# A change to a kernel

A Trainium2 kernel in raw Bass. Each change is traced through the code before it is run; then its result is given, and at the end why.

## The inputs

From the reference program:

~~~python
D_MODEL = 1024
BATCH = 1
SEQ = 512
DEPTH = 2
N_MIXERS = 2
SB_HEADS = 16
SB_HEAD_DIM = D_MODEL // SB_HEADS
Q_BLOCK = 128
D_RNN = (D_MODEL * 5) // 4
LRU_BLOCKS = 10
LRU_BLOCK_W = D_RNN // LRU_BLOCKS
CONV_W = 4
LRU_C = 8.0
D_FF = ((8 * D_MODEL // 3 + 127) // 128) * 128
N_SUB = 3
MACARON_W = 0.5
EPS = 1e-6
N_SB_LAYERS = (DEPTH + 1) // 2
N_LRU_LAYERS = DEPTH // 2
HEAD_DIM = 64
ROPE_THETA = 10000.0
RMS_EPS = 1e-6
N_BRANCH = 3
A_HEADS = 6
A_WIDTH = A_HEADS * HEAD_DIM
A_BLOCK = 256
A_TOPK = 3
A_QCHUNK = 32
B_HEADS = 6
B_WIDTH = B_HEADS * HEAD_DIM
B_KV_DIM = HEAD_DIM
B_TOPK = 256
B_IDX_HEADS = 4
B_IDX_DIM = HEAD_DIM
B_QCHUNK = 128
C_GROUPS = ((128, 1), (512, 4), (2048, 16))
C_SLOTS = 4
C_HEADS = C_SLOTS * len(C_GROUPS)
C_WIDTH = C_SLOTS * HEAD_DIM
C_BLOCK = 128
IN_WIDTH = sum(IN_SPLITS)
IN_OFFSETS = tuple(int(o) for o in np.cumsum(IN_SPLITS)[:-1])
_drawn_inputs = setup_inputs
def setup_inputs(seed=0):
    out = dict(first_inputs(seed))
    for name, value in second_inputs(seed + 1).items():
        if name != "x":
            out[name + "_2"] = value
    return out
def setup_inputs(seed=0):
    import zlib
    import numpy as np
    out = dict(_drawn_inputs(seed))
    spreads = {}
    factors = {'lru_b_r': 5.628, 'norm_g_2': 5.272, 'final_norm_g_2': 2.808}
    for name, (base, spread) in spreads.items():
        noise = np.random.default_rng([zlib.crc32(name.encode()), seed]).standard_normal(out[name].shape)
        drawn = base * np.exp(spread * noise) if base else spread * noise
        out[name] = jnp.asarray(drawn.astype(out[name].dtype))
    for name, factor in factors.items():
        out[name] = (out[name] * factor).astype(out[name].dtype)
    return out
~~~

## The kernel

This version passes the check below. Parts that the changes do not touch are left out, as marked.

~~~python
from contextlib import ExitStack
import numpy as np
import concourse.bass as bass
from concourse import mybir
F32 = mybir.dt.float32
F32R = mybir.dt.float32r
ALU = mybir.AluOpType
ACT = mybir.ActivationFunctionType
AX = mybir.AxisListType
P = 128
MASKED = -1.0e30
NOT_CAUSAL = -3.0e38
# ... lines 13 to 19 left out
class Line:
    def __init__(self, engine, steps):
        self.engine, self.steps, self.count, self.passed, self.newest = engine, steps, {}, {}, (None, 0)
    def up(self, sem, *step, by=1):
        n = self.count[id(sem)] = self.count.get(id(sem), 0) + by
        self.newest = (sem, n)
        if step:
            self.steps[step] = (sem, n)
        return sem, by
    def mark(self, *step):
        self.steps[step] = self.newest
    def wait_ge(self, sem, value):
        if value > self.passed.get(id(sem), 0):
            self.passed[id(sem)] = value
            self.engine.wait_ge(sem, value)
def build(nc, t, out):
    S, D = t["x"].shape[1:]
    KD = D // P
    NT = S // P
    FF = t["ffn_w_down"].shape[2]
    RNN = t["lru_w_out"].shape[1]
    NB = RNN // P
# ... lines 42 to 45 left out
    EPS = 1e-6
    HT = NT // 2
# ... lines 48 to 51 left out
    with ExitStack() as ctx:
        def sb(name, shape, dt=F32):
            return ctx.enter_context(nc.sbuf_tensor(name, shape, dt))
        def sem(name):
            return ctx.enter_context(nc.semaphore(name))
# ... lines 57 to 71 left out
        ones = sb("ones", [P, P])
# ... lines 73 to 76 left out
        mod_acc = sb("mod_acc", [P, D])
# ... lines 78 to 88 left out
        psum = ctx.enter_context(nc.psum_tensor("psum", [P, 8, 512], F32))
        flat = psum[:, :, :].rearrange("p b c -> p (b c)")
        s_product, s_turn, s_attend, s_sums = (sem(n) for n in ("product_summed", "transposed", "attention_summed", "column_sums"))
        s_high, s_taken, s_square, s_act = (sem(n) for n in ("w_high_cast", "psum_taken", "normed_act", "activated"))
        s_low, s_gemv, s_norm, s_vec = (sem(n) for n in ("w_low_left", "mod_summed", "normed_dve", "vector_done"))
        s_plow, s_const, s_pool = (sem(n) for n in ("w_low_left_pool", "constants_made", "pool_done"))
        s_raw = [sem(f"raw_loaded{i}") for i in range(NRAW)]
# ... lines 96 to 103 stand in the diff
            return steps.get(step, (None, 0)) if counting[0] else steps[step]
        def fence(q, name):
            for engine in ENGINES:
                q.wait_ge(*at("past", name, engine))
        def tiles(first, *shape):
            n = int(np.prod(shape))
            assert first + n <= AREA, (first, n)
            a = area[:, first:first + n]
            if len(shape) == 2:
                a = a.rearrange("p (a b) -> p a b", a=shape[0])
            return a
# ... lines 115 to 128 left out
        def v(name, i=0, n=1):
            return vec[:, col[name] + i:col[name] + i + n]
# ... lines 131 to 152 left out
        def piece(src, k, first=0):
# ... lines 154 to 156 left out
        def panel(stage, what, pieces, low="DVE"):
# ... lines 158 to 163 left out
        def back_panels(stage, row0, w, nk, last=True):
# ... lines 165 to 180 left out
        def plan():
# ... lines 182 to 206 left out
            for layer in range(2):
# ... lines 208 to 218 left out
                for jj in range(KD // 2):
                    if jj:
                        for b in range(3):
                            columns("m_g", b * D + jj * PANEL, PANEL)
                    panel(stage, ("branches", jj), [piece(b[:, jj * PANEL:(jj + 1) * PANEL], k1 - k0, k0 * PANEL) for b, (k0, k1) in zip(br, MERGED)])
# ... lines 224 to 229 stand in the diff
            entries.append(("w", i))
            n = KD + len(entries) - 1 - i
            if i not in unmixed and n < len(mod_panels):
                entries.append(("mod", n))
        raw_of = {entry: m for m, entry in enumerate(entries)}
        raw_at, before_in, newest_in = [], [], [None] * NRAW
        for m, (kind, i) in enumerate(entries):
            if m > raw_of["mod", len(mod_panels) - 1] or (kind == "w" and i in unmixed):
# ... lines 238 to 266 left out
        def first_bank(name, p):
            return pair_of(name, 1 + p)
# ... lines 269 to 275 left out
        MOD_OF = {"f0": (0, 0, 0.5), "sb": (0, 1, 1.0), "f1": (0, 2, 0.5), "f2": (1, 0, 0.5), "lru": (1, 1, 1.0), "f3": (1, 2, 0.5)}
        def gain_of(name, j):
            return {"end1": lambda: v("final_norm_g", j), "h0": lambda: v("norm_g_2", j), "h1": lambda: v("norm_g_2", KD + j)}.get(name, lambda: gain_in[:, j:j + 1])()
        def shift_of(name, j):
            if name not in MOD_OF:
                return None
            layer, sub, _ = MOD_OF[name]
            return mods[layer][:, 3 * sub * KD + j:3 * sub * KD + j + 1]
        n_acc, n_sq = [tiles(0, 2, S), tiles(14 * S, 2, S)], [tiles(2 * S, 2, S), tiles(16 * S, 2, S)]
        def square_of(c, h):
# ... lines 286 to 292 stand in the diff
        ffn_silu = [tiles((6 + i) * S, S) for i in range(4)]
        ffn_gated = [tiles((10 + i) * S, S) for i in range(4)]
        sb_q, sb_k, sb_v = ([tiles(2 * S * (2 * i + j), 2, S) for j in range(2)] for i in range(3))
        sb_v = [a.rearrange("p a b -> p (a b)").rearrange("p (t c) -> p t c", t=NT) for a in sb_v]
        sb_sp = [tiles(12 * S + TRI * x, TRI) for x in range(2)]
        sb_low, sb_high = ([sb_parts[:, 2 * i + x, :] for x in range(2)] for i in range(2))
        sb_w = [tiles(12 * S + TRI * 4, TRI), causal[:, :]]
        lru_wr, lru_wi = (tiles(2 * S + RNN * i, NB, P) for i in range(2))
        o = 2 * S + 2 * RNN
        lru_gelu, lru_xc = ([tiles(o + 2 * S * (2 * i + j), 2, S) for j in range(2)] for i in range(2))
        lru_rr, lru_ii, lru_aa, lru_th = (tiles(o + 2 * S * (4 + i), 2, S) for i in range(4))
# ... lines 304 to 472 left out
        def tensor(q):
# ... lines 474 to 476 left out
            only = [None]
# ... lines 478 to 491 left out
            def turn():
                if late[0] is None:
                    return
                layer, sub, part = late[0]
# ... lines 496 to 504 left out
            def split_to(i):
                for _, kind, x in entries_to(stream, i):
                    if kind == "mod":
                        layer, sub, part, kp = mod_panels[x]
                        if kp == 0:
                            turn()
                        if kp == KD // 2 - 1:
                            late[0] = (layer, sub, part)
# ... lines 513 to 555 left out
            def product_tokens(key, X, x_ready, n):
# ... lines 557 to 571 left out
                mm.then_inc(*q.up(s_product, "product", *key))
                q.mark("w_done", i)
# ... lines 574 to 580 stand in the diff
                        for j in range(KD):
                            e.matmul(psum[:, b, j:j + 1], first_mods[KD // 2][:, k * D + j * P:k * D + (j + 1) * P], v("c_act", k), start=(k, j) == (0, 0), stop=False,
                                     skip_group_check=True)
                    for h in range(2):
# ... lines 585 to 591 stand in the diff
            def turn_tables(first, last, name):
                b = base_of[name] = take_pair()
# ... lines 594 to 1131 left out
                q.mark("past", (stage, "merged"), "PE")
                project_back(stage, H, lambda k, h: (("merged_high", stage, k), ("merged_low", stage, k)), 0, KD, to_norm=AFTER[stage])
# ... lines 1134 to 1140 stand in the diff
                for n in range(NT):
                    m = e.transpose(psum[:, b + j % 2, n * P:(n + 1) * P], x_rows[:, n, j * P:(j + 1) * P], ident[:, :])
                if j % 2:
                    m.then_inc(*q.up(s_turn, "x_turned", j))
                    free_pair(b, ("x_first", j))
# ... lines 1146 to 1156 stand in the diff
            for bank in range(2):
                free[pair_of("f0", 0) + bank] = [("normed", "f0", 1)]
            ffn("f0")
# ... lines 1160 to 1166 left out
        def scalar(q):
            e = q.engine
            stream = [0]
            def split_to(i):
                for m, kind, x in entries_to(stream, i):
                    if kind == "w":
                        key, pieces, _ = panels[x]
                        n = sum(p[1] for p in pieces)
                        q.wait_ge(*at("landed", m))
                        if x >= NW:
                            q.wait_ge(*at("w_done", x - NW))
                        e.copy(w_high[x % NW][:, :n], raw[raw_at[m]][:, :n]).then_inc(*q.up(s_high, "w_high", x))
# ... lines 1179 to 1184 left out
            def load_sqrt(name):
                q.wait_ge(*at("past", "consts", "POOL"))
                q.wait_ge(*q.newest)
                e.activation(small[:, 1:2], small[:, 0:1], ACT.Sqrt).then_inc(*q.up(s_square))
            def squares(name, c, h=None):
# ... lines 1190 to 1206 left out
                m.then_inc(*q.up(s_square, "square", name, c, h))
            def spread(name, h):
                for which in range(2 if name == "h0" else 1):
                    mean, root = (stats[which][:, 4 * i + HT * h:4 * i + HT * (h + 1)] for i in range(2))
                    q.wait_ge(*at("norm_mean", name, h, which))
                    e.activation(root, mean, ACT.Sqrt).then_inc(*q.up(s_square, "norm_root", name, h, which))
            def apply(name, h, j0=0, j1=KD):
                for j in range(j0, j1):
                    hs, tmp = HALF[h], scaled_tile(name, j)
                    q.wait_ge(*at("scaled", name, h, j))
                    h_free(q, name, h)
                    shift = shift_of(name, j)
# ... lines 1219 to 1224 stand in the diff
                if stage == "f0":
                    split_to(i + 1)
# ... lines 1227 to 1234 left out
            def split_high(stage, j, k, src, *after):
                for step in after:
                    q.wait_ge(*at(*step))
                e.copy(Y[0][:, k, :], src).then_inc(*q.up(s_act, "y_high", stage, j))
            def project_back(stage, row0, to_norm=None):
# ... lines 1240 to 1245 left out
                if to_norm == "end2":
                    split_to(len(panels) - 1)
                    for h in range(2):
                        for n, part in ((0, 0), (0, 1), (1, 0), (1, 1)) if h == 0 else ((2, 0), (3, 0), (2, 1), (3, 1)):
                            q.wait_ge(*at("out_turned", n, part))
                            b = base_of.get(("out", n), 0) + part
                            e.activation(end_squares[2 * (n % 2) + part], psum[:, b, :], ACT.Square, accum_out=end_sums[part][:, n:n + 1]).then_inc(
# ... lines 1253 to 1297 left out
            def stick_breaking():
# ... lines 1299 to 1325 left out
                for p in range(PAIRS):
# ... lines 1327 to 1357 left out
                    for x in range(2):
# ... lines 1359 to 1364 left out
                        e.activation(sb_w[x], flat[:, x * TRI:(x + 1) * TRI], ACT.Exp).then_inc(*q.up(s_act, "sb_weighed", p, x))
# ... lines 1366 to 1368 left out
            def rglru():
# ... lines 1370 to 1374 left out
                def gelu(n0):
                    if n0 >= 4:
                        q.wait_ge(*at("lru_gated", n0 - 4))
                    e.activation(lru_gelu[n0 // 2 % 2], taken_product((stage, "gate", n0)), ACT.Gelu_apprx_tanh).then_inc(*q.up(s_taken, "gelu", n0))
                def recur(n0, between=()):
                    for m in range(2):
# ... lines 1381 to 1385 left out
                        e.activation(lru_rr[:, m, :], psum[:, base_of.get(("lru_r", n0), 0) + m, :], ACT.Sigmoid, bias=v("lru_b_r", n)).then_inc(
                            *q.up(s_act, "lru_rs", n))
                        q.wait_ge(*at("lru_i", n))
                        if n0 and m == 0:
                            q.wait_ge(*at("lru_scan", n0 - 1))
# ... lines 1391 to 1394 left out
                    for m in range(2):
# ... lines 1396 to 1398 left out
                        e.activation(lru_aa[:, m, :], lru_rr[:, m, :], ACT.Exp, scale=v("decay", n)).then_inc(*q.up(s_act))
                        if n0 and m == 0:
                            q.wait_ge(*at("lru_b", n0 - 2))
                        e.activation(lru_th[:, m, :], lru_rr[:, m, :], ACT.Tanh, scale=v("decay", n)).then_inc(*q.up(s_act, "lru_tanh", n))
                    q.wait_ge(*q.newest)
                    e.activation(lru_rr, lru_aa, ACT.Square).then_inc(*q.up(s_act, "lru_square", n0))
                def root(n0):
                    q.wait_ge(*at("lru_power", n0))
                    e.activation(lru_th, lru_th, ACT.Sqrt, scale=-1.0).then_inc(*q.up(s_act, "lru_root", n0))
                def out(n0):
                    for m in range(2):
# ... lines 1410 to 1416 stand in the diff
                pad(0)
                gelu(0)
                for n0 in range(0, NB, 2):
                    more = n0 + 2 < NB
# ... lines 1421 to 1438 left out
            def hybrid(layer):
# ... lines 1440 to 1467 left out
                for h in range(4):
                    q.wait_ge(*at("i_scores", stage, h))
                    q.wait_ge(*(at("index_added", stage, h - 2) if h > 1 else at("iw", stage)))
                    e.activation(L.SS[h % 2], flat[:, h % 2 * 1536:h % 2 * 1536 + TRI], ACT.Relu).then_inc(*q.up(s_act, "relu", stage, h))
# ... lines 1472 to 1567 left out
                def lse_rows():
                    q.wait_ge(*at("head_out", stage, n_pairs - 2))
                    for g, dil in enumerate((1, 4, 16)):
# ... lines 1571 to 1574 left out
                        e.copy(dst, src).then_inc(*q.up(s_act, "lse", stage, g))
                for p in range(-1, n_pairs + 1):
# ... lines 1577 to 1607 left out
                    if p == n_pairs - 1:
                        for g in range(3):
                            q.wait_ge(*at("mix_exponent", stage, g))
                            e.activation(L.lse_rows[g], L.lse_rows[g], ACT.Exp).then_inc(*q.up(s_act, "mix_exp", stage, g))
# ... lines 1612 to 1626 left out
                for j in range(KD):
                    q.wait_ge(*at("merged", stage, j // 2))
                    e.copy(H[0][:, j, :], L.merged[:, j, :]).then_inc(*q.up(s_act, "merged_high", stage, j))
                project_back(stage, 0, AFTER[stage])
            q.wait_ge(*at("c_vec_turned"))
# ... lines 1632 to 1637 stand in the diff
                e.copy(xT[:, j - 1:j + 1, :], psum[:, b:b + 2, :]).then_inc(*q.up(s_act, "x_first", j))
# ... lines 1639 to 1652 stand in the diff
            q.mark("past", ("norm", "f0"), "ACT")
            ffn("f0")
# ... lines 1655 to 1660 left out
            hybrid(1)
        def vector(q):
# ... lines 1663 to 1674 stand in the diff
                        m = e.scalar_tensor_tensor(acc, w, c, acc, ALU.mult, ALU.add)
                    m.then_inc(*q.up(s_gemv, "first_sum", part))
            def turn():
                if late[0]:
                    biased(*late[0])
                    late[0] = None
            def biased(layer, sub, part):
                b, o = base_of.get(("mod", layer, sub, part), 0), (3 * sub + part) * KD
                q.wait_ge(*at("mod_turned", layer, sub, part))
                q.wait_ge(*at("vec"))
                dst, bias = mods[layer][:, o:o + KD], v(f"mod_b{layer}", o, KD)
                if (layer, sub) == (0, 0) and part < 2:
                    e.tensor_tensor(dst, psum[:, b, 0:KD], bias, ALU.add).then_inc(*q.up(s_vec, "mod", layer, sub, part))
                    return
                rows = psum[:, b:b + 2, :].rearrange("p b (j r) -> p (b j) r", r=P)
                e.tensor_reduce(dst, rows, AX.X, ALU.add).then_inc(*q.up(s_vec))
                q.wait_ge(*q.newest)
                e.tensor_tensor(dst, dst, bias, ALU.add).then_inc(*q.up(s_vec, "mod", layer, sub, part))
            def split_to(i):
                for m, kind, x in entries_to(stream, i):
                    if kind == "mod":
                        mod_step(m, x)
                        continue
                    key, pieces, low = panels[x]
                    if low == "DVE":
                        n = sum(p[1] for p in pieces)
                        q.wait_ge(*at("w_high", x))
                        e.tensor_tensor(w_low[raw_at[m]][:, :n], raw[raw_at[m]][:, :n], w_high[x % NW][:, :n].bitcast(F32), ALU.subtract).then_inc(
                            *q.up(s_low, "w_low", x))
            def mod_step(m, x):
                layer, sub, part, kp = mod_panels[x]
# ... lines 1706 to 1710 left out
                q.wait_ge(*at("c_act"))
# ... lines 1712 to 1728 left out
            def gains(name):
                if name not in MOD_OF:
# ... lines 1731 to 1737 stand in the diff
                    *q.up(s_vec, "gain", name))
            def out_gain(stage):
                layer, sub, weight = MOD_OF[stage]
                m, o = mods[layer], 3 * sub * KD
                q.wait_ge(*at("mod", layer, sub, 2))
                e.tensor_scalar(gain_out[:, :], m[:, o + 2 * KD:o + 3 * KD], 1.0, weight, ALU.add, ALU.mult).then_inc(*q.up(s_vec, "out_gain", stage))
            def squares(name, c, h):
# ... lines 1745 to 1752 left out
                m.then_inc(*q.up(s_norm, "square_added", name, i))
                if c == HALVES[-1]:
                    q.mark("squares", name, h)
            def spread(name, h):
                b = norm_bank(name, h)
                q.wait_ge(*(at("row_square", NT - 1) if name == "f0" else at("gathered", name, h)))
                for which in range(2 if name == "h0" else 1):
                    mean, root, y2 = (stats[which][:, 4 * i + HT * h:4 * i + HT * (h + 1)] for i in range(3))
                    sums = row_sums[:, HT * h:HT * (h + 1)] if name == "f0" else psum[:, b, which * HT:(which + 1) * HT]
                    if which:
                        r = stats[0][:, 4 + HT * h:4 + HT * (h + 1)]
                        e.tensor_tensor(y2, r, r, ALU.mult).then_inc(*q.up(s_norm))
                        q.wait_ge(*q.newest)
                        e.tensor_tensor(mean, sums, y2, ALU.mult).then_inc(*q.up(s_norm))
                        q.wait_ge(*q.newest)
                        sums = mean
                    e.tensor_scalar(mean, sums, 1.0 / D, EPS, ALU.mult, ALU.add).then_inc(*q.up(s_norm, "norm_mean", name, h, which))
                    q.wait_ge(*at("norm_root", name, h, which))
                    newton(mean, root, y2)
                    q.wait_ge(*at("past", "consts", "POOL"))
                    for n in range(HT):
# ... lines 1774 to 1783 stand in the diff
                for h in range(2):
                    for n in range(HT * h, HT * (h + 1)):
                        m = e.tensor_scalar(inv[:, n * P:(n + 1) * P], ident[:, :], root[:, n:n + 1], None, ALU.mult)
                    m.then_inc(*q.up(s_norm, "norm_diag", "f0", h, 0))
            def result(h):
                tokens = slice(HT * h, HT * (h + 1))
                mean, root, y2 = (stats[0][:, 4 * i + HT * h:4 * i + HT * (h + 1)] for i in range(3))
# ... lines 1791 to 1793 left out
                e.tensor_tensor(y2, end_sums[0][:, tokens], end_sums[1][:, tokens], ALU.add).then_inc(*q.up(s_norm))
                q.wait_ge(*q.newest)
                e.tensor_scalar(mean, y2, 1.0 / D, EPS, ALU.mult, ALU.add).then_inc(*q.up(s_norm, "norm_mean", "end2", h, 0))
                q.wait_ge(*at("norm_root", "end2", h, 0))
                newton(mean, root, y2)
                q.wait_ge(*at("end_gain"))
                for n in range(HT * h, HT * (h + 1)):
                    b = base_of.get(("out", n), 0)
                    for part in range(2):
                        cols = slice(part * S, (part + 1) * S)
                        e.scalar_tensor_tensor(out_rows[:, n, cols], psum[:, b + part, :], root[:, n - HT * h:n - HT * h + 1], end_gain[:, cols],
                                               ALU.mult, ALU.mult).then_inc(*q.up(s_norm, "out_rows", n, part))
            def newton(mean, root, y2):
                e.reciprocal(root, root).then_inc(*q.up(s_norm))
                q.wait_ge(*q.newest)
                e.tensor_tensor(y2, root, root, ALU.mult).then_inc(*q.up(s_norm))
                q.wait_ge(*q.newest)
                e.scalar_tensor_tensor(y2, y2, -0.5, mean, ALU.mult, ALU.mult).then_inc(*q.up(s_norm))
                q.wait_ge(*q.newest)
                e.scalar_tensor_tensor(root, y2, 1.5, root, ALU.add, ALU.mult).then_inc(*q.up(s_norm))
# ... lines 1814 to 1820 stand in the diff
            def apply(name, h, j0=0, j1=KD):
# ... lines 1822 to 1824 left out
                def ended(name, j):
                    q.wait_ge(*at("x", name, j, h))
                    e.scalar_tensor_tensor(xT[:, j, hs], xT[:, j, hs], gain_of(name, j), spread_inv[0], ALU.mult, ALU.mult).then_inc(
                        *q.up(s_norm, "final", name, j, h))
                def scaled(j):
                    if name == "h0":
                        ended("end1", j)
                        q.mark("x", "h0", j, h)
                    q.wait_ge(*at("x", name, j, h))
                    if name in MOD_OF:
                        q.wait_ge(*at("gain", name))
                    fence(q, ("norm", name))
                    if j > 1:
                        q.wait_ge(*at("h_high", name, j - 2, h))
                        q.wait_ge(*at("h_low", name, j - 2, h))
                    for step in scaled_free(name):
                        q.wait_ge(*at(*step))
                    if h and j < 2:
                        q.wait_ge(*at("h_low", name, KD - 2 + j, 0))
                    e.scalar_tensor_tensor(scaled_tile(name, j), xT[:, j, hs], gain_of(name, j), spread_inv[name == "h0"], ALU.mult, ALU.mult).then_inc(
                        *q.up(s_norm, "scaled", name, h, j))
                def rest(j):
                    shift, high = shift_of(name, j), H[0][:, j, hs].bitcast(F32)
                    h_free(q, name, h)
                    q.wait_ge(*at("h_high", name, j, h))
# ... lines 1850 to 1861 stand in the diff
            def first_products(stage):
                i = number[stage, *FIRST[stage][0]]
                if stage == "f0":
# ... lines 1865 to 2018 left out
            def rglru():
# ... lines 2020 to 2034 left out
                def power(n0):
                    q.wait_ge(*at("lru_square", n0))
                    e.scalar_tensor_tensor(lru_th, lru_rr, 1.0, lru_th, ALU.add, ALU.mult).then_inc(*q.up(s_vec, "lru_power", n0))
                def scan(n0):
# ... lines 2039 to 2041 left out
                    q.wait_ge(*q.newest)
# ... lines 2043 to 2048 stand in the diff
                        if n >= KD and m == 0:
                            q.wait_ge(*at("product", stage, "back", 0, NC - 1))
                        split_low(stage, n, n % KD, lru_rr[:, m, :])
# ... lines 2052 to 2078 left out
            def hybrid(layer):
# ... lines 2080 to 2082 left out
                def rope_rest(name, c0, *after):
                    dil, parts = L.dilation(name, c0), L.parts(name, c0)
                    for m, dst in enumerate(L.dests[name, c0]):
# ... lines 2086 to 2090 left out
                        q.wait_ge(*at("swapped", stage, name, c0))
# ... lines 2092 to 2303 left out
                for jj in range(KD // 2):
# ... lines 2305 to 2312 left out
                    for b in range(3):
                        base = base_of.get(("branch", stage, jj, b), 0)
                        q.wait_ge(*at("branch", stage, jj, b))
                        q.wait_ge(*at("merge_gate", stage, "m_g", b * D + jj * PANEL))
# ... lines 2317 to 2324 left out
                fence(q, (stage, "merged"))
# ... lines 2326 to 2339 stand in the diff
            stick_breaking()
# ... lines 2341 to 2346 left out
        def gpsimd(q):
            e = q.engine
            stream = [0]
            def split_to(i):
                for m, kind, x in entries_to(stream, i):
                    if kind == "w" and panels[x][2] == "POOL":
                        n = sum(p[1] for p in panels[x][1])
                        q.wait_ge(*at("w_high", x))
                        e.tensor_tensor(w_low[raw_at[m]][:, :n], raw[raw_at[m]][:, :n], w_high[x % NW][:, :n].bitcast(F32), ALU.subtract).then_inc(
                            *q.up(s_plow, "w_low", x))
# ... lines 2357 to 2377 left out
            def stick_breaking():
# ... lines 2379 to 2384 left out
                for p in range(PAIRS):
                    for x in range(2):
# ... lines 2387 to 2389 left out
                        m.then_inc(*q.up(s_pool, "sb_masked", p, x))
                    for x in range(2):
# ... lines 2392 to 2394 left out
                        m.then_inc(*q.up(s_pool, "sb_zeroed", p, x))
                q.mark("past", (stage, "heads"), "POOL")
                q.wait_ge(*at("sb_out", PAIRS - 1))
                e.memset(causal[:, :], 0.0).then_inc(*q.up(s_pool))
# ... lines 2399 to 2402 left out
                m.then_inc(*q.up(s_pool, "causal_made"))
                project_back(stage, 0, AFTER[stage])
            def rglru():
                stage = "lru"
                def second(n0):
# ... lines 2408 to 2416 stand in the diff
                    second(n0)
                project_back(stage, EARLY, AFTER[stage])
            def hybrid(layer):
                stage = f"h{layer}"
                L = hybrid_views(layer)
                def rope_cos(name, c0, *after):
# ... lines 2423 to 2428 left out
                    q.wait_ge(*at("swapped", stage, name, c0))
# ... lines 2430 to 2432 left out
                    e.tensor_tensor(to, src, cos, ALU.mult).then_inc(*q.up(s_pool, "rope_cos", stage, name, c0, 0))
# ... lines 2434 to 2445 left out
                m.then_inc(*q.up(s_pool, "index_masked", stage))
# ... lines 2447 to 2454 left out
                def groups_rows():
                    sel = L.sel[0:4, :, :]
                    q.wait_ge(*at("head_out", stage, len(L.pairs) - 2))
                    e.memset(sel, 1.0).then_inc(*q.up(s_pool))
# ... lines 2459 to 2464 left out
                def dilated_mask(g):
# ... lines 2466 to 2469 left out
                    e.memset(mk, 0.0).then_inc(*q.up(s_pool))
                    q.wait_ge(*q.newest)
                    if g == 0:
# ... lines 2473 to 2475 left out
                        m.then_inc(*q.up(s_pool, "mask", stage, g))
# ... lines 2477 to 2545 left out
        def sync(q):
            e = q.engine
            stream = [0]
            def mod_piece(i):
                layer, sub, part, kp = mod_panels[i]
                c0 = (3 * sub + part) * D
                return piece(t["mod_w"][layer, 2 * kp * P:(2 * kp + 2) * P, c0:c0 + D], 2)
# ... lines 2553 to 2560 left out
            def split_to(i):
                last = raw_of["w", min(i + 2, len(panels) - 1)]
                while stream[0] <= last:
                    load_entry(stream[0])
                    stream[0] += 1
# ... lines 2566 to 2601 left out
            def hybrid(layer):
                stage = f"h{layer}"
                L = hybrid_views(layer)
                def swap(name, c0):
# ... lines 2606 to 2609 left out
                    for r in range(0, parts[0], HD):
                        m = sum(1 for p in parts[:n] if p > r)
                        for a, b in ((r, r + 32), (r + 32, r)):
                            e.dma_start(L.rope_y[a:a + 32, 0:m, :], L.rope_x[b:b + 32, 0:m, :]).then_inc(*q.up(s_swap, "swapped", stage, name, c0, by=16))
                def copy_half(which, dst, *after):
                    for step in after:
                        q.wait_ge(*at(*step))
                    e.dma_start(dst[HD:P, :, :], dst[0:HD, :, :]).then_inc(*q.up(s_dup, "copied_half", stage, which, by=16))
# ... lines 2618 to 2639 left out
                                    *q.up(s_swap_tile[m], "swapped", stage, name, c0, m, by=16))
# ... lines 2641 to 2650 left out
                for jj in range(KD // 2):
                    if jj:
                        for b in range(3):
                            take((stage, "m_g", b * D + jj * PANEL))
                    take((stage, "branches", jj))
                project_back(stage, 0)
                if layer:
# ... lines 2658 to 2670 stand in the diff
                r = 0
                for name, n in names:
# ... lines 2673 to 2678 left out
                    e.dma_start(t_rows[r:r + n, g, :], src).then_inc(*q.up(s_tab, "tables", by=16))
# ... lines 2680 to 2683 left out
            e.dma_start(rope_c[:, :], t["rope_cos"]).then_inc(*q.up(s_rope, by=16))
            e.dma_start(rope_s[:, :], t["rope_sin"]).then_inc(*q.up(s_rope, "rope_tables", by=16))
# ... lines 2686 to 2698 left out
            q.wait_ge(*at("stored"))
# ... lines 2700 to 2746 left out
~~~

## The check

Each version is built for the chip and then run in the instruction-level simulator with its race detector on. The run must end, and the outputs must be finite and agree with the reference within bounds. A version can fail by a data race, a semaphore race, a deadlock, NaN or inf, wrong values, a read of memory that it has not written, or a refusal by the build. The simulator fills memory that was never written with NaN and refuses most reads of bytes that still belong to an earlier tile.

## Change 1, to the kernel above

~~~diff
--- before.py
+++ after.py
@@ -96,8 +96,9 @@
         s_end = sem("end_gain_loaded")
         s_swap_tile = [sem(f"swapped_tile{i}") for i in range(2)]
         s_first = [sem(f"first_mods{i}") for i in range(KD)]
-        s_c, s_in, s_tab, s_rope, s_swap, s_out, s_gate_w, s_dup = (sem(n) for n in (
-            "c_loaded", "x_loaded", "tables_loaded", "rope_loaded", "swapped", "stored", "gate_w_loaded", "copied_half"))
+        s_in = [sem(f"x_loaded{i}") for i in range(NT // 2)]
+        s_c, s_tab, s_rope, s_swap, s_out, s_gate_w, s_dup = (sem(n) for n in (
+            "c_loaded", "tables_loaded", "rope_loaded", "swapped", "stored", "gate_w_loaded", "copied_half"))
         steps, base_of = {}, {}
         counting = [True]
         def at(*step):
@@ -224,6 +225,7 @@
                 back_panels(stage, 0, t["w_out_2"][layer], KD)
         plan()
         mod_panels = [(layer, sub, part, kp) for layer in range(2) for sub in range(3) for part in range(3) for kp in range(KD // 2)]
+        FIRST_PARTS = (1, 0)
         entries = []
         first_mods = [a[:, i, :, :].rearrange("p k s -> p (k s)")[:, j * 2 * D:(j + 1) * 2 * D] for a in (h_plain, y_plain) for i in range(2) for j in range(2)]
         for i in range(len(panels)):
@@ -286,7 +288,7 @@
             i = len(HALVES) * h + HALVES.index(c)
             return i, [sq[:, :, HALF[i % 2]] for sq in n_sq]
         row_sums, row_squares = small[:, 64:64 + NT], tiles(10 * S, NT, D)
-        first_acc = [mod_acc[:, :], tiles(20 * S, D)]
+        first_acc = {FIRST_PARTS[0]: mod_acc[:, :], FIRST_PARTS[1]: tiles(20 * S, D)}
         stats = [small[:, 80:96], small[:, 60:76]]
         spread_from = [inv, mod_acc]
         x_rows, t_rows = tiles(0, NT, D), tiles(NT * D, len(groups), P)
@@ -574,7 +576,7 @@
                 return base
             def first_turn(part):
                 b = base_of["mod", 0, 0, part] = take_pair()
-                if part:
+                if part == FIRST_PARTS[1]:
                     q.wait_ge(*at("first_mods", KD // 2))
                     q.wait_ge(*at("c_act"))
                     for k in range(2):
@@ -585,7 +587,7 @@
                         broadcast("f0", h)
                 q.wait_ge(*at("first_sum", part))
                 for j in range(KD):
-                    m = e.matmul(psum[:, b, j:j + 1], first_acc[part][:, j * P:(j + 1) * P], ones[:, 0:1], start=part == 0, stop=True,
+                    m = e.matmul(psum[:, b, j:j + 1], first_acc[part][:, j * P:(j + 1) * P], ones[:, 0:1], start=part == FIRST_PARTS[0], stop=True,
                                  skip_group_check=True)
                 m.then_inc(*q.up(s_sums, "mod_turned", 0, 0, part))
                 free_pair(b, ("mod", 0, 0, part))
@@ -1134,7 +1136,8 @@
             q.wait_ge(*at("past", "consts", "POOL"))
             q.wait_ge(*at("c_in"))
             turn_tables(0, 1, "c_vec")
-            q.wait_ge(*at("x_in"))
+            for n in range(NT // 2):
+                q.wait_ge(*at("x_in", n))
             for j in range(KD):
                 if j % 2 == 0:
                     b = base_of["x_turned", j] = take_pair()
@@ -1146,11 +1149,11 @@
             q.wait_ge(*at("tables"))
             turn_tables(1, len(groups), "vec")
             base_of["passage", "f0"] = 0
-            first_turn(0)
+            first_turn(FIRST_PARTS[0])
             for h in range(2):
                 wait_free(norm_bank("f0", h))
-            only[0] = 0
-            first_turn(1)
+            only[0] = first_bank("f0", 1)
+            first_turn(FIRST_PARTS[1])
             only[0] = None
             q.mark("past", ("norm", "f0"), "PE")
             split_to(0)
@@ -1219,6 +1222,7 @@
                     if shift is None:
                         e.copy(H[0][:, j, hs], tmp).then_inc(*q.up(s_square, "h_high", name, j, h))
                     else:
+                        q.wait_ge(*at("mod", *MOD_OF[name][:2], 0))
                         e.activation(H[0][:, j, hs], tmp, ACT.Identity, bias=shift).then_inc(*q.up(s_square, "h_high", name, j, h))
             def first_products(stage):
                 i = number[stage, *FIRST[stage][0]]
@@ -1410,7 +1414,7 @@
                         n = n0 + m
                         if n >= KD and m == 0:
                             q.wait_ge(*at("product", stage, "back", 0, NC - 1))
-                        split_high(stage, n, n % KD, lru_rr[:, m, :], ("lru_gated", n0))
+                        split_high(stage, n, n % KD, lru_rr[:, m, :], ("lru_gated", n))
                 first_products(stage)
                 q.mark("past", (stage, "area"), "ACT")
                 fence(q, (stage, "area"))
@@ -1632,6 +1636,13 @@
             e.copy(vec[:, 0:KD], psum[:, 0, 0:KD]).then_inc(*q.up(s_act, "c_vec"))
             q.wait_ge(*q.newest)
             e.activation(v("c_act", 0, KD), v("c", 0, KD), ACT.Silu).then_inc(*q.up(s_act, "c_act"))
+            for n in range(NT):
+                q.wait_ge(*at("x_in", n // 2))
+                e.activation(row_squares[:, n, :], x_rows[:, n, :], ACT.Square, accum_out=row_sums[:, n:n + 1]).then_inc(*q.up(s_act, "row_square", n))
+            load_sqrt("f0")
+            mean, root = (stats[0][:, 4 * i:4 * i + NT] for i in range(2))
+            q.wait_ge(*at("norm_mean", "f0", 0, 0))
+            e.activation(root, mean, ACT.Sqrt).then_inc(*q.up(s_square, "norm_root", "f0", 0, 0))
             for j in range(1, KD, 2):
                 q.wait_ge(*at("x_turned", j))
                 b = base_of.get(("x_turned", j - 1), 0)
@@ -1639,14 +1650,8 @@
                 for jj in (j - 1, j):
                     q.mark("x", "f0", jj, 0)
                     q.mark("x", "f0", jj, 1)
-            for n in range(NT):
-                e.activation(row_squares[:, n, :], x_rows[:, n, :], ACT.Square, accum_out=row_sums[:, n:n + 1]).then_inc(*q.up(s_act, "row_square", n))
             q.wait_ge(*at("vec_turned"))
             e.copy(vec[:, KD:n_vec], psum[:, base_of.get("vec", 0), 0:n_vec - KD]).then_inc(*q.up(s_act, "vec"))
-            load_sqrt("f0")
-            mean, root = (stats[0][:, 4 * i:4 * i + NT] for i in range(2))
-            q.wait_ge(*at("norm_mean", "f0", 0, 0))
-            e.activation(root, mean, ACT.Sqrt).then_inc(*q.up(s_square, "norm_root", "f0", 0, 0))
             for i, a in enumerate((neg_tri, neg_ones)):
                 e.copy(neg_parts[:, i, :], a).then_inc(*q.up(s_act, "neg_parts"))
             split_to(0)
@@ -1663,12 +1668,13 @@
             e = q.engine
             stream, late = [0], [None]
             def first_sums(part, kp):
-                q.wait_ge(*at("first_mods", part * KD // 2 + kp))
+                i = FIRST_PARTS.index(part) * KD // 2 + kp
+                q.wait_ge(*at("first_mods", i))
                 q.wait_ge(*at("c_act"))
                 acc = first_acc[part]
                 for k in range(2):
-                    w, c = first_mods[part * KD // 2 + kp][:, k * D:(k + 1) * D], v("c_act", 2 * kp + k)
-                    if kp == part and k == 0:
+                    w, c = first_mods[i][:, k * D:(k + 1) * D], v("c_act", 2 * kp + k)
+                    if kp == FIRST_PARTS.index(part) and k == 0:
                         m = e.tensor_scalar(acc, w, c, None, ALU.mult)
                     else:
                         q.wait_ge(*q.newest)
@@ -1731,7 +1737,6 @@
                     return
                 layer, sub, weight = MOD_OF[name]
                 m, o = mods[layer], 3 * sub * KD
-                q.wait_ge(*at("mod", layer, sub, 0))
                 q.wait_ge(*at("mod", layer, sub, 1))
                 q.wait_ge(*at("vec"))
                 e.scalar_tensor_tensor(gain_in[:, :], m[:, o + KD:o + 2 * KD], 1.0, v("norm_g", (3 * layer + sub) * KD, KD), ALU.add, ALU.mult).then_inc(
@@ -1774,10 +1779,12 @@
                         o = (HT * h + n) * P
                         m = e.tensor_scalar(spread_from[which][:, o:o + P], ident[:, :], root[:, n:n + 1], None, ALU.mult)
                     m.then_inc(*q.up(s_norm, "norm_diag", name, h, which))
+            def first_mean():
+                mean = stats[0][:, 0:NT]
+                q.wait_ge(*at("row_square", NT - 1))
+                e.tensor_scalar(mean, row_sums, 1.0 / D, EPS, ALU.mult, ALU.add).then_inc(*q.up(s_norm, "norm_mean", "f0", 0, 0))
             def first_spread():
                 mean, root, y2 = (stats[0][:, 4 * i:4 * i + NT] for i in range(3))
-                q.wait_ge(*at("row_square", NT - 1))
-                e.tensor_scalar(mean, row_sums, 1.0 / D, EPS, ALU.mult, ALU.add).then_inc(*q.up(s_norm, "norm_mean", "f0", 0, 0))
                 q.wait_ge(*at("norm_root", "f0", 0, 0))
                 newton(mean, root, y2)
                 q.wait_ge(*at("past", "consts", "POOL"))
@@ -1814,7 +1821,7 @@
                 q.wait_ge(*q.newest)
             def scaled_free(name):
                 if name == "f0":
-                    return [("mod", 0, 0, 1)]
+                    return [("mod", 0, 0, FIRST_PARTS[0])]
                 stage = [a for a, b in AFTER.items() if b == name][0]
                 row0 = {"lru": EARLY}.get(stage, ROWS_OF_FF[-1][0] if stage in FFN else 0)
                 return [("x_added", stage, row0, 1, 1)]
@@ -1850,12 +1857,18 @@
                     if shift is None:
                         m = e.tensor_tensor(H[1][:, j, hs], scaled_tile(name, j), high, ALU.subtract)
                     else:
+                        q.wait_ge(*at("mod", *MOD_OF[name][:2], 0))
                         m = e.scalar_tensor_tensor(H[1][:, j, hs], scaled_tile(name, j), shift, high, ALU.add, ALU.subtract)
                     m.then_inc(*q.up(s_norm, "h_low", name, j, h))
                 scaled(j0)
+                if (name, h) == ("f0", 0):
+                    scaled(j0 + 1)
+                    split_to(0)
+                    biased(0, 0, FIRST_PARTS[1])
                 for j in range(j0, j1):
                     if j + 1 < j1:
-                        scaled(j + 1)
+                        if (name, h, j) != ("f0", 0, 0):
+                            scaled(j + 1)
                         if j + 1 == KD - 1:
                             q.mark("normed", name, h)
                     rest(j)
@@ -2043,6 +2056,11 @@
                     for m in range(2):
                         e.tensor_tensor_scan(lru_rr[:, m, :], lru_aa[:, m, :], lru_ii[:, m, :], 0.0, ALU.mult, ALU.add).then_inc(
                             *q.up(s_vec, "lru_scan", n0 + m))
+                    if n0 == NB - 2:
+                        q.wait_ge(*q.newest)
+                        q.wait_ge(*at("gelu", n0))
+                        e.tensor_tensor(lru_rr[:, 1, :], lru_rr[:, 1, :], lru_gelu[n0 // 2 % 2][:, 1, :], ALU.mult).then_inc(
+                            *q.up(s_vec, "lru_gated", n0 + 1))
                 def out(n0):
                     for m in range(2):
                         n = n0 + m
@@ -2326,14 +2344,15 @@
                 for j in range(KD - 2, KD):
                     merged_low(j)
                 project_back(stage, 0, x_of(stage), AFTER[stage])
-            for part in range(2):
-                for kp in range(part, KD // 2):
-                    first_sums(part, kp)
-                    if (part, kp) == (0, KD // 2 - 1):
-                        biased(0, 0, 0)
-                        first_spread()
-            split_to(0)
-            biased(0, 0, 1)
+            gain_part, shift_part = FIRST_PARTS
+            for kp in range(KD // 2):
+                if kp == 3:
+                    first_mean()
+                first_sums(gain_part, kp)
+            first_spread()
+            for kp in range(1, KD // 2):
+                first_sums(shift_part, kp)
+            biased(0, 0, gain_part)
             gains("f0")
             q.mark("past", ("norm", "f0"), "DVE")
             ffn("f0")
@@ -2408,9 +2427,15 @@
                     q.wait_ge(*at("lru_is", n0 + 1))
                     q.wait_ge(*at("conv", n0 + 1))
                     e.tensor_tensor(lru_ii, lru_ii, lru_xc[n0 // 2 % 2], ALU.mult).then_inc(*q.up(s_pool, "lru_ix", n0))
+                    q.wait_ge(*at("gelu", n0))
+                    if n0 == NB - 2:
+                        q.wait_ge(*at("lru_scan", n0))
+                        e.tensor_tensor(lru_rr[:, 0, :], lru_rr[:, 0, :], lru_gelu[n0 // 2 % 2][:, 0, :], ALU.mult).then_inc(*q.up(s_pool, "lru_gated", n0))
+                        return
                     q.wait_ge(*at("lru_scan", n0 + 1))
-                    q.wait_ge(*at("gelu", n0))
-                    e.tensor_tensor(lru_rr, lru_rr, lru_gelu[n0 // 2 % 2], ALU.mult).then_inc(*q.up(s_pool, "lru_gated", n0))
+                    e.tensor_tensor(lru_rr, lru_rr, lru_gelu[n0 // 2 % 2], ALU.mult).then_inc(*q.up(s_pool))
+                    for m in range(2):
+                        q.mark("lru_gated", n0 + m)
                 first_products(stage)
                 q.mark("past", (stage, "area"), "POOL")
                 for n0 in range(0, NB, 2):
@@ -2658,13 +2683,14 @@
                     fence(q, (stage, "merged"))
                     e.dma_start(end_gain, t["final_norm_g_2"].partition_broadcast(P)).then_inc(*q.up(s_end, "end_gain", by=16))
             def load_first(i):
-                e.dma_start(first_mods[i].rearrange("p (k n) -> p k n", k=2), mod_piece(i)[3]).then_inc(*q.up(s_first[i], "first_mods", i, by=16))
+                src = mod_piece(FIRST_PARTS[2 * i // KD] * KD // 2 + i % (KD // 2))[3]
+                e.dma_start(first_mods[i].rearrange("p (k n) -> p k n", k=2), src).then_inc(*q.up(s_first[i], "first_mods", i, by=16))
             e.dma_start(t_rows[0:KD, 0, :], t["c"].rearrange("a (n p) -> (a n) p", p=P)).then_inc(*q.up(s_c, "c_in", by=16))
             load_first(0)
             load_first(1)
             for n in range(NT // 2):
                 e.dma_start(x_rows[:, 2 * n:2 * n + 2, :], t["x"][0, 2 * n * P:(2 * n + 2) * P, :].rearrange("(n p) d -> p n d", p=P)).then_inc(
-                    *q.up(s_in, "x_in", by=16))
+                    *q.up(s_in[n], "x_in", n, by=16))
             load_first(2)
             load_first(3)
             for g, names in list(enumerate(groups))[1:]:
~~~

### Trace

**Step 1. Inventory, in diff order.**
- `s_in` becomes NT//2 = 2 semaphores, one per `x_in` DMA.
- `FIRST_PARTS = (1, 0)`: the gain part goes first, the shift part second. `first_acc` becomes a dict: part 1 in `mod_acc`, part 0 in `tiles(20 * S, D)`.
- PE: `first_turn` conditions follow FIRST_PARTS; both `x_in` are awaited; the second turn is confined to `first_bank("f0", 1)` rather than bank 0.
- ACT: a `mod` part 0 wait in `apply`; `lru_gated` keyed by n; squares, `load_sqrt` and the root move ahead of the x copies.
- DVE: `first_sums` indices; `gains` drops its part 0 wait; `first_mean` is split off; `scaled_free`; `rest` waits on part 0; `apply` for f0, h=0 runs `scaled(1)`, `split_to(0)`, `biased(0,0,0)`; the last rglru gate is split; the start sequence is reordered.
- POOL: `second` for n0 = NB-2. SP: `load_first` source and per-n `x_in`.

**Step 2. Do load, sum and turn agree on which piece sits where?** KD = 8. `load_first(0)`: FIRST_PARTS[0] = 1, so `mod_piece(4)` = (0,0,1,0). `load_first(3)`: `mod_piece(7)`, part 1, kp 3. `load_first(4)`: FIRST_PARTS[1] = 0, so `mod_piece(0)`; `load_first(7)` is piece 3. DVE `first_sums(1, kp)`: i = 0*8//2 + kp = kp. `first_sums(0, kp)`: i = 4 + kp. Both match.

Initialisation: part 1 has index 0, so kp 0, k 0 runs `tensor_scalar`. Part 0 has index 1, so kp 1 initialises and kp 0 is left to PE, which reads `first_mods[4]`, that is part 0, kp 0. Nothing is omitted or doubled.

PE start flags: part 1 starts each column. Part 0 starts once at (k, j) == (0, 0), then adds with `start=part == FIRST_PARTS[0]` false. By the Trainium skill's PSUM page a start clears bits over the bank, not data. Part 1's columns are each complete in one matmul; part 0 has a single clear, then adds. Values are right.

**Step 3. Does `first_mean` break the accumulation chain?** It falls between kp 2 and kp 3. At kp 3, k 0, `q.wait_ge(*q.newest)` now names s_norm from `norm_mean`, not s_gemv. The accumulator's last write was issued earlier on the same DVE queue. The Trainium skill's ScalarE/VectorE queues are strict FIFO, and its Vector page says a next op starts only after the pipe empties. The semaphore of the later `first_mean` is thus reached after the older op. The kernel already relies on this: `norm_diag` increments only on the last of two diagonal writes, and its reader needs both. Ordered.

**Step 4. Early row squares.** ACT waits `x_in`, n // 2: n = 0,1 on semaphore 0, n = 2,3 on semaphore 1, each 16 from one DMA covering rows 2n..2n+1. The removed route through `x_turned` is replaced. `row_squares` covers 10S..18S, `first_acc[0]` 20S..22S and `x_rows` 0..8S: disjoint. Separate semaphores also prevent one DMA's increments from filling the other's wait.

Could ACT stall PE? The ACT root waits `norm_mean`; DVE `first_mean` waits `row_square` 3 after three gain sums, which need pieces 0 to 2 and `c_act`. `c_act` precedes the squares on ACT. PE, blocked for pairs by `x_first`, is in none of those waits. No cycle.

`load_sqrt` waits for the constants itself. `mean` is written at small 80:84, root at 84:88; newton follows the `norm_root` wait.

**Step 5. Moved shift.** `gains` reads only `m[:, o + KD:o + 2 * KD]`, part 1, with its wait kept. Shift readers are ACT `apply` and DVE `rest`; both now wait on `("mod", layer, sub, 0)`. Any other reader would lie in unseen lines.

DVE order for f0, h=0: scaled(0), scaled(1), `split_to(0)`, `biased(0,0,0)`, then j=0 skips its `scaled(1)`, rest(0), j=1 scaled(2), and finally rest(7). `scaled(2)` waits `h_high` 0, which needs `mod` 0, already issued. scaled(1) needs no `h_high`. Should `apply("f0", 0)` be called in two ranges, the block would run twice; the calls are left out, and the j = 0 guard agrees with one range.

**Step 6. Fence cycle?** `scaled` fences on PE's `past`, whose newest is `mod_turned` 0,0,0. `scaled` fences on PE's `past`, whose newest is `mod_turned` 0,0,0, and that needs `first_sum` 0 and the broadcasts, which need `norm_diag`; DVE issues `first_sum` 0 and `norm_diag` before `biased(0, 0, gain_part)`. ACT's `past` needs w_high 0 and the copies, not w_low. The later DVE `split_to(0)` is therefore not awaited by anything that it waits for. Closed.

**Step 7. PSUM pair 0.** Formerly the last turn sat in pair 0, and `scaled_free` waited for its reader. The scaled tiles appear to use that pair: `free[pair_of("f0", 0) + bank] = [("normed", "f0", 1)]`. What now keeps `scaled` behind earlier readers? `gains` waits `vec`, an ACT copy issued after every `x_first` copy, and the fence covers PE's writes. DVE's own `biased(0,0,1)` precedes, and `scaled_free` waits for it. Sufficient whichever pair the gain turn took.

The shift turn's pair is freed by `("mod", 0, 0, part)`. The first products need `h_low`, issued after `biased(0,0,0)` on DVE, so no product overwrites it early. The body of `norm_bank` is left out; nothing printed puts it on that pair.

**Step 8. Buffers under `first_mods`.** They lie in `h_plain` and `y_plain`. ACT writes H after `scaled` and `mod` 0, which follow all sums and PE's read. `mod_acc` is read by PE before `mod_turned` part 1, as DVE awaits in `biased`. Safe.

**Step 9. rglru.** NB = 10. For n0 = 0..6 POOL gates both columns and marks n0, n0+1. For n0 = 8 POOL waits `lru_scan` 8 and `gelu` 8, and writes column 0, key 8. DVE waits newest (scan 9) and `gelu` 8, and writes column 1, key 9. Columns are disjoint and `lru_gelu[0]` is only read. ACT `split_high` waits `lru_gated` n, 8 then 9. `gelu(n0)` waits n0-4, at most 4, always marked. All operands are SBUF, legal for POOL and DVE. `gelu` 8 waits only on `lru_gated` 4 and its product, so DVE's new wait adds no visible cycle.

**Step 10. Weighing.** No fault follows from the printed lines. The riskiest new access is `scaled` writing the passage pair before the shift is biased; `q.wait_ge(*at("vec"))` in `gains`, with the norm fence, closes it. What remains is unseen bank helpers and `apply` calls. The forecast is a pass.

Verdict before the run: it passes the check (chance of passing: 83 in 100).

### Result

The version passed the check. It also gave the right result on a Trainium2 chip.

## Why change 1 passed

A near version failed with a semaphore race:

~~~text
SemaphoreRace: Activation (I-18144) waits for semaphore $131 x_loaded >= 16, which can be met by SP (I-55) (incremented it to 16) and also by SP (I-56) (incremented it to 32): on hardware the wait may pass after either.
~~~

From that version to this one (the hunks that bear on the fault; 6 others are left out):

~~~diff
--- before.py
+++ after.py
@@ -97,6 +97,7 @@
         s_swap_tile = [sem(f"swapped_tile{i}") for i in range(2)]
         s_first = [sem(f"first_mods{i}") for i in range(KD)]
-        s_c, s_in, s_tab, s_rope, s_swap, s_out, s_gate_w, s_dup = (sem(n) for n in (
-            "c_loaded", "x_loaded", "tables_loaded", "rope_loaded", "swapped", "stored", "gate_w_loaded", "copied_half"))
+        s_in = [sem(f"x_loaded{i}") for i in range(NT // 2)]
+        s_c, s_tab, s_rope, s_swap, s_out, s_gate_w, s_dup = (sem(n) for n in (
+            "c_loaded", "tables_loaded", "rope_loaded", "swapped", "stored", "gate_w_loaded", "copied_half"))
         steps, base_of = {}, {}
         counting = [True]
@@ -1136,5 +1137,6 @@
             q.wait_ge(*at("c_in"))
             turn_tables(0, 1, "c_vec")
-            q.wait_ge(*at("x_in", NT // 2 - 1))
+            for n in range(NT // 2):
+                q.wait_ge(*at("x_in", n))
             for j in range(KD):
                 if j % 2 == 0:
@@ -2677,5 +2691,5 @@
             for n in range(NT // 2):
                 e.dma_start(x_rows[:, 2 * n:2 * n + 2, :], t["x"][0, 2 * n * P:(2 * n + 2) * P, :].rearrange("(n p) d -> p n d", p=P)).then_inc(
-                    *q.up(s_in, "x_in", n, by=16))
+                    *q.up(s_in[n], "x_in", n, by=16))
             load_first(2)
             load_first(3)
~~~

Change 1 could most easily have broken at the new early reads of `x_rows`. ACT now runs `q.wait_ge(*at("x_in", n // 2))` before squaring row tiles 0 and 1, while the second x load may still be in flight.

The keeping lines are `s_in = [sem(f"x_loaded{i}") for i in range(NT // 2)]` and `*q.up(s_in[n], "x_in", n, by=16)`. Each of the two DMAs has its own semaphore, so 16 means that one load's increments and no other's.

The near version gave both loads one `s_in`, raised to 16 and then 32. ACT's wait for `x_in` 0 became `x_loaded >= 16`, and the message says that I-55 or I-56 could meet it. The rule is in the message and in the Trainium skill's DMA page: two DMAs in flight on one semaphore can fill a partial count before the first has landed, as observed on trn2. Whether the near version harms a chip run was not run.

PE's lone wait for the last load, 32 on the shared semaphore, covered both loads. With split semaphores its own count would be that of the second load alone, so the loop over `range(NT // 2)` waits for each. The kernel before change 1 also shared `s_in`, but its only printed wait was PE's `at("x_in")`, the full 32.

The trace in hindsight. The forecast was right. Step 4 decided it: "Separate semaphores also prevent one DMA's increments from filling the other's wait" is the fact that the near version's message confirms. Step 10 instead ranked the passage pair in PSUM as the riskiest access; no run shown tests that ranking.

Step 3 overstates the Vector page in saying that a next op starts only after the pipe empties: the page adds that a next op that is not held starts earlier. The recounts agree: NB is 10, `row_squares` is 10S to 18S, and two loads each add 16. Step 3's order rests better on the semaphore wait, which the skill page says removes a stale read, than on the pipe flush, which that page says is no visibility fence.

Step 7 rested on left-out bank helpers, steps 5 and 9 on left-out readers and waits. The pass settles these for the check, and the chip run gave the right result.

To carry over. When a change adds a wait for the first of several DMAs that share a semaphore, check whether a later DMA's increments can meet that partial count. Once the semaphore is split per load, check that every reader of all the loads is ordered after each one.
